# A change to a kernel

A Trainium2 kernel in raw Bass. Each change is traced through the code before it is run; then its result is given, and at the end why.

## The inputs

From the reference program:

~~~python
D_MODEL = 1024
BATCH = 1
SEQ = 1024
DEPTH = 1
HEAD_DIM = 128
ATTN_GROUPS = ((128, 1), (512, 4), (2048, 16))
N_GROUPS = 3
HEADS_PER_GROUP = 4
ATTN_QKV_W = N_GROUPS * HEADS_PER_GROUP * HEAD_DIM
ATTN_OUT = HEADS_PER_GROUP * HEAD_DIM
CONV_CH = 512
CONV_WIDTH = 31
N_MEM = 256
N_XHEADS = 4
XATTN_W = N_XHEADS * HEAD_DIM
N_BRANCH = 3
D_FF = 2816
FFN_CONV_WIDTH = 3
N_BUCKETS = 32
MAX_DISTANCE = 2048
N_REL_HEADS = N_GROUPS * HEADS_PER_GROUP
RMS_EPS = 1e-6
LN_EPS = 1e-5
N_IN = 3 * ATTN_QKV_W + 2 * CONV_CH + XATTN_W + N_BRANCH * D_MODEL
IN_SPLITS = (ATTN_QKV_W, 2 * ATTN_QKV_W, 3 * ATTN_QKV_W,
             3 * ATTN_QKV_W + CONV_CH, 3 * ATTN_QKV_W + 2 * CONV_CH,
             3 * ATTN_QKV_W + 2 * CONV_CH + XATTN_W)
kernel_name = "hybrid_gated_dilated_conformer_block"
_drawn_inputs = setup_inputs
def setup_inputs(seed: int = 0) -> dict:
    key = jax.random.key(seed)
    ks = iter(jax.random.split(key, 32))
    nrm = lambda shape, scale: scale * jax.random.normal(next(ks), shape, jnp.float32)
    L = DEPTH
    return {
        "x": nrm((BATCH, SEQ, D_MODEL), 1.0),
        "mem": nrm((BATCH, N_MEM, D_MODEL), 1.0),
        "rel_bias_table": nrm((N_BUCKETS, N_REL_HEADS), 0.2),
        "attn_norm_w": 1.0 + nrm((L, D_MODEL), 0.02),
        "w_in": nrm((L, D_MODEL, N_IN), D_MODEL ** -0.5),
        "b_gate": nrm((L, N_BRANCH * D_MODEL), 0.02),
        "q_norm_w": 1.0 + nrm((L, N_GROUPS, HEAD_DIM), 0.02),
        "k_norm_w": 1.0 + nrm((L, N_GROUPS, HEAD_DIM), 0.02),
        "w_attn_o": nrm((L, ATTN_OUT, D_MODEL), ATTN_OUT ** -0.5),
        "conv_dw_w": nrm((L, CONV_WIDTH, CONV_CH), CONV_WIDTH ** -0.5),
        "conv_dw_b": nrm((L, CONV_CH), 0.02),
        "conv_ln_w": 1.0 + nrm((L, CONV_CH), 0.02),
        "conv_ln_b": nrm((L, CONV_CH), 0.02),
        "w_conv_o": nrm((L, CONV_CH, D_MODEL), CONV_CH ** -0.5),
        "mem_norm_w": 1.0 + nrm((L, D_MODEL), 0.02),
        "w_mem_kv": nrm((L, D_MODEL, 2 * XATTN_W), D_MODEL ** -0.5),
        "xq_norm_w": 1.0 + nrm((L, HEAD_DIM), 0.02),
        "xk_norm_w": 1.0 + nrm((L, HEAD_DIM), 0.02),
        "w_cross_o": nrm((L, XATTN_W, D_MODEL), XATTN_W ** -0.5),
        "w_out": nrm((L, D_MODEL, D_MODEL), D_MODEL ** -0.5),
        "ffn_norm_w": 1.0 + nrm((L, D_MODEL), 0.02),
        "w_up": nrm((L, D_MODEL, 2 * D_FF), D_MODEL ** -0.5),
        "ffn_conv_w": nrm((L, FFN_CONV_WIDTH, 2 * D_FF), FFN_CONV_WIDTH ** -0.5),
        "ffn_conv_b": nrm((L, 2 * D_FF), 0.02),
        "w_down": nrm((L, D_FF, D_MODEL), D_FF ** -0.5),
    }
def setup_inputs(seed=0):
    import zlib
    import numpy as np
    out = dict(_drawn_inputs(seed))
    spreads = {}
    factors = {'rel_bias_table': 4.21,
     'attn_norm_w': 6.904,
     'b_gate': 8.0,
     'q_norm_w': 8.0,
     'k_norm_w': 8.0,
     'conv_dw_b': 22.068,
     'conv_ln_w': 33.485,
     'conv_ln_b': 35.491,
     'mem_norm_w': 8.0,
     'xq_norm_w': 8.0,
     'xk_norm_w': 8.0,
     'ffn_norm_w': 15.25,
     'ffn_conv_b': 15.006}
    for name, (base, spread) in spreads.items():
        noise = np.random.default_rng([zlib.crc32(name.encode()), seed]).standard_normal(out[name].shape)
        drawn = base * np.exp(spread * noise) if base else spread * noise
        out[name] = __import__('jax').numpy.asarray(drawn.astype(out[name].dtype))
    for name, factor in factors.items():
        out[name] = (out[name] * factor).astype(out[name].dtype)
    return out
~~~

## The kernel

This version passes the check below. Parts that the changes do not touch are left out, as marked.

~~~python
import math
from contextlib import ExitStack
import numpy as np
import concourse.bass as bass
from concourse import mybir
F32 = mybir.dt.float32
F32R = mybir.dt.float32r
ALU = mybir.AluOpType
ACT = mybir.ActivationFunctionType
AX = mybir.AxisListType
P = 128
S = 1024
D = 1024
NT = S // P
# ... lines 15 to 18 left out
NG = 3
# ... lines 20 to 25 left out
N_MEM = 256
MT = N_MEM // P
# ... lines 28 to 85 left out
def build(nc, x, mem, rel_bias_table, attn_norm_w, w_in, b_gate, q_norm_w, k_norm_w, w_attn_o, conv_dw_w,
# ... lines 87 to 93 left out
    with ctx:
# ... lines 95 to 99 left out
        whi = at("whi", RING * slot_bytes, [RING, CW], F32R)
        wlo = at("wlo", 2 * RING * slot_bytes, [RING, CW], F32R)
        ACTS = 3 * RING * slot_bytes
        act_hi = at("act_hi", ACTS, [KT, S], F32R)
        act_lo = at("act_lo", ACTS + KT * S * 4, [KT, S], F32R)
        SMALL = ACTS + 2 * KT * S * 4
        ident = at("ident", SMALL, [P])
        mirror_sb = at("mirror_sb", SMALL + 512, [P])
        vecs = at("vecs", SMALL + 1024, [NVECS])
        STATS = SMALL + 1024 + (NVECS * 4 + 31) // 32 * 32
        sumsq = at("sumsq", STATS, [NT])
        meansq = at("meansq", STATS + 32, [NT])
        rstd = at("rstd", STATS + 64, [2, NT])
        minus_half = at("minus_half", STATS + 128, [NT])
        softstat = at("softstat", STATS + 160, [4, 2, NH])
        recip_l = at("recip_l", STATS + 288, [2, NH])
        moments = at("moments", STATS + 320, [2, 8])
        ln_sums = at("ln_sums", STATS + 384, [6])
        row_stats = at("row_stats", STATS + 416, [3, NT + MT])
        row_sumsq, row_meansq, row_scale = (row_stats[:, i, :] for i in range(3))
        FREE = (STATS + 536 + 511) // 512 * 512
        psum = ctx.enter_context(nc.psum_tensor("psum", [P, 8, CW], F32))
        def banks(b, n=2):
            return psum[:, b:b + n, :].rearrange("p b c -> p (b c)")
        bias_lines = nc.dram_tensor("bias_lines", (NG, NH, LINE), F32).ap()
        group_out = [nc.dram_tensor(f"group_out{g}", (S, NH * HD + 2 * NH), F32).ap() for g in range(NG)]
        h_dram = nc.dram_tensor("h_scratch", (S, D), F32).ap()
        def sem(name):
            return ctx.enter_context(nc.semaphore(name))
        w_loaded = [sem(f"w_loaded{p}") for p in range(RING)]
        w_hi = sem("w_hi")
        w_lo = [sem("w_lo_even"), sem("w_lo_odd")]
        w_freed = sem("w_freed")
        def load_slot(sp, turn, pos, src):
            if not (isinstance(turn, int) and turn == 0):
                sp.wait_ge(w_lo[pos % 2], 4 * (turn - 1) + pos // 2 + 1)
            sp.dma_start(stage[:, pos, :], src).then_inc(w_loaded[pos], 16)
        def split_hi(act, turn, pos):
            act.wait_ge(w_loaded[pos], 16 * (turn + 1))
            if not (isinstance(turn, int) and turn == 0):
                act.wait_ge(w_freed, RING * (turn - 1) + pos + 1)
            nc.scalar.copy(whi[:, pos, :], stage[:, pos, :]).then_inc(w_hi, 1)
        def split_lo(dve, turn, pos):
            dve.wait_ge(w_hi, RING * turn + pos + 1)
            nc.vector.tensor_tensor(wlo[:, pos, :], stage[:, pos, :], whi[:, pos, :].bitcast(F32),
                              ALU.subtract).then_inc(w_lo[pos % 2], 1)
        def wait_slot(pe, turn, pos):
            pe.wait_ge(w_lo[pos % 2], 4 * turn + pos // 2 + 1)
        def splits_act(act, turn, first=0, end=RING):
            for pos in range(first, end):
                split_hi(act, turn, pos)
        def splits_dve(dve, turn, first=0, end=RING):
            for pos in range(first, end):
                split_lo(dve, turn, pos)
        def piece(w, k, col):
            return w[k * P:(k + 1) * P, col:col + CW]
        sources = []
        for col in (0, CW):
            sources.append([piece(w_mem_kv, k, col) for k in range(KT)])
        for g in range(NG):
            for col in (COL_K, COL_V, COL_Q):
                sources.append([piece(w_in, k, col + g * CW) for k in range(KT)])
        for col in (COL_GLU, COL_VAL, COL_XQ):
            sources.append([piece(w_in, k, col) for k in range(KT)])
        for b, gate in enumerate((2, 1, 0)):
            pieces = []
            for j in range(2):
                pieces += [piece(w_in, k, COL_GATE + gate * D + j * CW) for k in range(KT)]
                pieces += [piece(w_branch_o[b], k, j * CW) for k in range(FT)]
            sources += [pieces[i * RING:(i + 1) * RING] for i in range(3)]
        for j in range(2):
            sources.append([piece(w_out, k, j * CW) for k in range(KT)])
        def load_turns(sp, first, last):
            for turn in range(first, last):
                for pos in range(RING):
                    load_slot(sp, turn, pos, sources[turn][pos])
        def three(pe, dst, lhs, rhs, first, last):
            nc.tensor.matmul(dst, lhs[1], rhs[0], start=first, stop=False, skip_group_check=True)
            nc.tensor.matmul(dst, lhs[0], rhs[1], start=False, stop=False, skip_group_check=True)
            return nc.tensor.matmul(dst, lhs[0], rhs[0], start=False, stop=last, skip_group_check=True)
# ... lines 180 to 193 stand in the diff
            for k in range(KT):
                if first:
                    wait_slot(pe, turn, k)
                mm = three(pe, psum[:, gemm_bank(index), :], lhs(k), (whi[:, k, :], wlo[:, k, :]), k == 0, k == KT - 1)
                if last:
                    mm.then_inc(w_freed, 1)
                elif k == KT - 1:
                    mm.then_inc(gemm_done, 1)
                if between:
                    between(k)
        def wait_gemm(eng, index):
            if index < 2 * MT:
                chunk, last = index // MT, index % MT == MT - 1
            else:
                chunk, last = 2 + (index - 2 * MT) // NT, (index - 2 * MT) % NT == NT - 1
            if chunk < BASE_GLU // RING:
                turn = chunk
            elif chunk == BASE_GLU // RING:
                turn = BASE_CROSS // RING
            else:
                turn = BASE_WOUT // RING + chunk - BASE_GLU // RING - 1
            if last:
                eng.wait_ge(w_freed, RING * (turn + 1))
            else:
                eng.wait_ge(gemm_done, index + 1 - chunk)
        def act_tile(tokens):
            return lambda k: (act_hi[:, k, tokens], act_lo[:, k, tokens])
        def group_tile(g, t):
            def pick(a, k):
                if g == 0:
                    return a[:, k, t * P:(t + 1) * P]
                if g == 1:
                    r, b = t // 2, t % 2
                    return a[:, k, r + b * 4 * P:r + (b + 1) * 4 * P - 3:4]
                return a[:, k, t:t + 8 * P - 7:8]
            return lambda k: (pick(act_hi, k), pick(act_lo, k))
        row_ss = sem("row_ss")
        row_ms = sem("row_ms")
        row_rstd = sem("row_rstd")
        row_scaled = sem("row_scaled")
        row_tr = sem("row_tr")
        row_hi = sem("row_hi")
        row_lo = sem("row_lo")
        class Rows:
            def __init__(self, before, rows, junk, tiles, batch, wcol, hi, lo, stat=0, banks=lambda b: (4, 5, 6, 7)):
                self.rows, self.junk, self.tiles, self.batch, self.wcol = rows, junk, tiles, batch, wcol
                self.hi, self.lo, self.stat, self.banks = hi, lo, stat, banks
                self.tile0 = before.tile0 + before.tiles if before else 0
                self.batch0 = before.batch0 + before.tiles // before.batch if before else 0
                self.bank0 = before.bank0 + before.tiles // before.batch * KT if before else 0
            def bank(self, b, k):
                return self.banks(b)[k % 4]
        def rows_act_squares(act, r, which, ready):
            for t in which:
                ready(act, t)
                if r.tile0 + t >= 1:
                    act.wait_ge(row_ss, r.tile0 + t)
                nc.scalar.activation(r.junk[:], r.rows[:, t, :], ACT.Square,
                                     accum_out=row_sumsq[:, r.stat + t:r.stat + t + 1]).then_inc(row_ss, 1)
        def rows_pool(pool, r, b):
            s = slice(r.stat + b * r.batch, r.stat + (b + 1) * r.batch)
            pool.wait_ge(row_ss, r.tile0 + (b + 1) * r.batch)
            nc.gpsimd.tensor_scalar(row_meansq[:, s], row_sumsq[:, s], 1.0 / D, RMS_EPS, ALU.mult,
                                    ALU.add).then_inc(row_ms, 1)
            pool.wait_ge(row_ms, r.batch0 + b + 1)
            nc.gpsimd.tensor_tensor(row_scale[:, s], row_meansq[:, s], minus_half[:, 0:r.batch],
                                    ALU.pow).then_inc(row_rstd, 1)
        def rows_dve_scale(dve, r, b):
            dve.wait_ge(row_rstd, r.batch0 + b + 1)
            for t in range(b * r.batch, (b + 1) * r.batch):
                nc.vector.tensor_scalar(r.rows[:, t, :], r.rows[:, t, :], row_scale[:, r.stat + t:r.stat + t + 1],
                                        None, ALU.mult).then_inc(row_scaled, 1)
        def rows_pe_bank(pe, r, b, k):
            n = r.bank0 + b * KT + k
            if n >= 4:
                pe.wait_ge(row_lo, n - 3)
            if r.bank(b, k) < 2:
                pe.wait_ge(gemm_freed, io + 2 * NT)
            for i in range(r.batch):
                mm = nc.tensor.transpose(psum[:, r.bank(b, k), i * P:(i + 1) * P],
# ... lines 274 to 291 left out
        mem_rows = at("mem_rows", FREE + 4096, [MT, D])
# ... lines 293 to 304 left out
        MEM_KV = [("mk_hi", [NH, N_MEM]), ("mk_lo", [NH, N_MEM]), ("mv_hi", [MT, CW]), ("mv_lo", [MT, CW])]
        new_kv = [at("new_" + name, FREE + 74752 + i * 4096, shape, F32R) for i, (name, shape) in enumerate(MEM_KV)]
        kv_dram = [nc.dram_tensor(name, [P] + shape, F32).ap() for name, shape in MEM_KV]
        mr = Rows(None, mem_rows, x_junk, MT, MT, V_MEM_NORM, mem_hi, mem_lo, NT)
# ... lines 309 to 343 left out
        hn_sq = sem("hn_sq")
        hn_ss = sem("hn_ss")
# ... lines 346 to 349 left out
        hn_lo = sem("hn_lo")
# ... lines 351 to 360 left out
        o_read = sem("o_read")
# ... lines 362 to 369 left out
        def norm_act_square(act, n, index, sq):
# ... lines 371 to 373 left out
            nc.scalar.activation(sq[:], psum[:, gemm_bank(index), :], ACT.Square).then_inc(hn_sq, 1)
# ... lines 375 to 385 left out
        def norm_dve_scale(dve, n, index, qn):
# ... lines 387 to 389 left out
            nc.vector.tensor_tensor(qn[:].rearrange("p (h d) -> p h d", h=NH),
                                    psum[:, gemm_bank(index), :].rearrange("p (h d) -> p h d", h=NH),
                                    rstd[:, n % 2, 0:NH].unsqueeze(2).to_broadcast([P, NH, HD]),
                                    ALU.mult).then_inc(gemm_freed, 1)
        def norm_pe(pe, n, index, qn):
            pe.wait_ge(gemm_freed, index + 1)
            if n >= 1:
                pe.wait_ge(hn_lo, n)
            for h in range(NH):
                tr = nc.tensor.transpose(psum[:, norm_bank(n), h * HD:(h + 1) * HD], qn[:, h * HD:(h + 1) * HD], ident[:])
            tr.then_inc(hn_tr, 1)
        def norm_heads(n):
            return psum[:, norm_bank(n), :].rearrange("p (h t) -> p h t", h=NH)
# ... lines 403 to 407 left out
        def norm_dve_lo(dve, n, wcol, hi, lo):
            dve.wait_ge(hn_hi, n + 1)
            nc.vector.scalar_tensor_tensor(lo, norm_heads(n), vecs[:, wcol:wcol + 1], hi.bitcast(F32), ALU.mult,
                                           ALU.subtract).then_inc(hn_lo, 1)
        def values_hi(act, n, index, hi):
            wait_gemm(act, index)
            nc.scalar.copy(hi, psum[:, gemm_bank(index), :]).then_inc(v_hi_done, 1)
        def values_lo(dve, n, index, hi, lo):
            dve.wait_ge(v_hi_done, n + 1)
            nc.vector.tensor_tensor(lo, psum[:, gemm_bank(index), :], hi.bitcast(F32), ALU.subtract).then_inc(gemm_freed, 1)
        mem_tiles = [lambda k, t=t: (mem_hi[:, k, t * P:(t + 1) * P], mem_lo[:, k, t * P:(t + 1) * P])
                     for t in range(MT)]
        def key_cols(a, t):
            return a[:, :, t * P:(t + 1) * P]
        def memory_stage():
# ... lines 423 to 438 left out
            def scalar(act):
                rows_act_squares(act, mr, range(MT), lambda e, t: e.wait_ge(mem_loaded, 16))
# ... lines 441 to 449 left out
                for k in range(KT):
                    if k == 4:
                        values_hi(act, 0, MT, new_kv[2][:, 0, :])
# ... lines 453 to 458 left out
                values_hi(act, 1, MT + 1, new_kv[2][:, 1, :])
# ... lines 460 to 466 left out
            def vector(dve):
# ... lines 468 to 492 left out
                values_lo(dve, 0, MT, new_kv[2][:, 0, :], new_kv[3][:, 0, :])
# ... lines 494 to 497 left out
                values_lo(dve, 1, MT + 1, new_kv[2][:, 1, :], new_kv[3][:, 1, :])
                copy_line(2)
                rows_dve_scale(dve, xr, 1)
            def tensor(pe):
                pe.wait_ge(ident_loaded, 16)
                pe.wait_ge(row_scaled, MT)
# ... lines 504 to 536 left out
                token_gemm(pe, MT, 1, mem_tiles[0], True, False, lambda k: between_values(0, k))
                bias_line(1)
                token_gemm(pe, MT + 1, 1, mem_tiles[1], False, True, lambda k: between_values(1, k))
# ... lines 540 to 547 left out
        mv = [at("mv_hi", FREE + 40960, [MT, CW], F32R), at("mv_lo", FREE + 45056, [MT, CW], F32R)]
# ... lines 549 to 596 left out
        class Tile:
            def __init__(self, kind, g, t, i):
                self.kind, self.g, self.t = kind, g, t
                self.index = 2 * MT + i
                self.turn = BASE_CROSS // RING if kind == "X" else BASE_ATT // RING + i // NT
                self.n = MT + 2 * NT * g + (NT if kind == "Q" else 0) + t
                self.v = MT + NT * g + t
                self.a = NT * g + t
                self.prev = kind == "Q" and (t > 0 if g == 0 else t % 2 == 1 if g == 1 else False)
# ... lines 606 to 609 left out
                self.paired = kind == "Q"
                self.low_bank = 6 if kind == "Q" and g == NG - 1 else gemm_bank(self.index)
                self.narrow = kind == "Q" and self.width == P
                self.sq, self.qn, self.qT, self.sc, self.pt = (
                    (x_sq, x_qn, x_qT, x_sc, x_pt) if kind == "X" else (sq, qn, qT, sc, pt))
        tiles = []
        for g in range(NG):
            for kind in "KVQ":
                tiles += [Tile(kind, g, t, len(tiles) + t) for t in range(NT)]
        tiles += [Tile("X", NG, t, len(tiles) + t) for t in range(NT)]
        N_TILES = len(tiles)
        NARROW = [tl.a for tl in tiles if tl.narrow]
        assert tiles[NT - 1].index == 2 * MT + NT - 1
        A_Q = NG * NT
        A_ALL = A_Q + NT
        GROUP_TILES = range(0, N_TILES - NT)
        CROSS_TILES = range(N_TILES - NT, N_TILES)
        def tile_of(part, i, kinds):
            return tiles[i] if i in part and tiles[i].kind in kinds else None
# ... lines 629 to 637 left out
        def pair_bank(tl, h):
            return psum[:, tl.low_bank if h < 2 else 7, h % 2 * 2 * P:(h % 2 + 1) * 2 * P].rearrange(
                "p (z d) -> p z d", z=2)
        def pair_parts(tl):
            halves = (psum[:, b, :].rearrange("p (h z d) -> p h z d", h=2, z=2) for b in (tl.low_bank, 7))
            return [(half[:, :, 0, :], half[:, :, 1, :]) for half in halves]
        def two(pe, dst, one, both, other, first, last):
            nc.tensor.matmul(dst, one, both, start=first, stop=False, skip_group_check=True)
            return nc.tensor.matmul(dst[:, 0, :], other, both[:, 0, :], start=False, stop=last, skip_group_check=True)
# ... lines 647 to 658 left out
        def feature_half(pe, bank, slots, acts, f, half, first, last, done, between=None):
            for k, s in enumerate(slots):
                turn, pos = s // RING, s % RING
                if first:
                    wait_slot(pe, turn, pos)
                mm = three(pe, psum[:, bank + half, :],
                           (whi[:, pos, f * P:(f + 1) * P], wlo[:, pos, f * P:(f + 1) * P]),
                           (acts[0][:, k, half * CW:(half + 1) * CW], acts[1][:, k, half * CW:(half + 1) * CW]),
                           k == 0, k == len(slots) - 1)
                if last:
                    mm.then_inc(w_freed, 1)
                elif half == 1 and k == len(slots) - 1:
                    mm.then_inc(done, 1)
                if between:
                    between(k)
        def wait_feature(eng, done, n):
            chunk, gate = n // 4, done is gate_done
            if n % 4 < 3:
                eng.wait_ge(done, n + 1 - chunk)
            elif chunk == 0:
                eng.wait_ge(w_freed, BASE_GLU + (1 if gate else 2) * RING)
            else:
                b, j = (chunk - 1) // 2, (chunk - 1) % 2
                eng.wait_ge(w_freed, BASE_BRANCH + b * SLOTS_BRANCH + j * 12 + (8 if gate else 12))
        act_pair = (act_hi, act_lo)
        def gate_features(pe, before, slots, step=None, start=0):
            for f in range(start, 4):
                n = before + f
                if n >= 2:
                    pe.wait_ge(sig_done, n - 1)
                for half in range(2):
                    feature_half(pe, n % 2 * 2, slots, act_pair, f, half, f == 0 and half == 0,
                                 f == 3 and half == 1, gate_done,
                                 step and (lambda k, base=(2 * f + half) * KT: step(base + k)))
        def value_features(pe, before, slots, acts):
            for f in range(4):
                n = before + f
                if n >= 2:
                    pe.wait_ge(prod_done, n - 1)
                for half in range(2):
                    feature_half(pe, 4 + n % 2 * 2, slots, acts, f, half, f == 0 and half == 0,
                                 f == 3 and half == 1, val_done)
        PAD = CONV_W - 1
        u = at("u", FREE + 65536, [FT, S + 32])
        acc = at("acc", FREE + 65536 + FT * (S + 32) * 4, [S])
        pad_set = sem("pad_set")
        conv_done = sem("conv_done")
        turn_glu = BASE_GLU // RING
        glu_slots = range(BASE_GLU, BASE_GLU + RING)
        def conv_weight(f, tap):
            return vecs[:, V_DW + f * CONV_W + tap:V_DW + f * CONV_W + tap + 1]
        acc_odd = at("acc_odd", FREE + 65536 + FT * (S + 32) * 4 + 4096, [S])
        conv_taps = [[(f, tap) for tap in reversed(range(CONV_W))] for f in range(FT)]
        def in_turn(a, b):
            return [step for pair in zip(a, b) for step in pair]
        HEAD = 7
        REST = CONV_W - HEAD
        conv_list = (conv_taps[0][:HEAD] + in_turn(conv_taps[0][HEAD:], conv_taps[1][:REST])
                     + in_turn(conv_taps[1][REST:], conv_taps[2][:HEAD]) + in_turn(conv_taps[2][HEAD:], conv_taps[3][:REST])
                     + conv_taps[3][REST:])
        N_CONV = len(conv_list)
        assert sorted(conv_list) == sorted(sum(conv_taps, []))
        conv_sum = [acc[:], acc_odd[:], acc[:], acc_odd[:]]
        def conv_step(dve, n):
            f, tap = conv_list[n]
            w, total, src = conv_weight(f, tap), conv_sum[f], u[:, f, tap:tap + S]
            if tap < CONV_W - 1 and (f, tap + 1) in conv_list:
                dve.wait_ge(conv_done, conv_list.index((f, tap + 1)) + 1)
            if tap == CONV_W - 1:
                dve.wait_ge(pad_set, 1)
                dve.wait_ge(prod_done, f + 1)
                if f == 1:
                    dve.wait_ge(sig_done, 3)
                if f >= 2:
                    dve.wait_ge(conv_done, conv_list.index((f - 2, 0)) + 1)
                step = nc.vector.tensor_scalar(total, src, w, vecs[:, V_DW_B + f:V_DW_B + f + 1], ALU.mult, ALU.add)
            else:
                step = nc.vector.scalar_tensor_tensor(u[:, f, 0:S] if tap == 0 else total, src, w, total,
                                                      ALU.mult, ALU.add)
            step.then_inc(conv_done, 1)
        conv_steps = iter(range(N_CONV))
# ... lines 740 to 746 stand in the diff
                    tl = tiles[i]
                    if i == NT // 2:
# ... lines 749 to 760 stand in the diff
                        between = lambda k: None if k % 2 else rows_pe_bank(pe, xr, 1, (i - 2) * 4 + k // 2)
                    token_gemm(pe, tl.index, tl.turn, tl.lhs, tl.t == 0, tl.last, between)
                    if tl.kind == "V" and tl.t == 0:
                        pe.wait_ge(bias_loaded, 16 * (tl.g + 1))
                        if tl.g >= 1:
                            pe.wait_ge(s_read, NT * tl.g)
                        for j in range(2):
                            mm = nc.tensor.matmul(psum[:, 3 + j, :], mirror_sb[:],
                                                  hankel[:, 2 * j:2 * j + 2, :].rearrange("p h c -> p (h c)"),
                                                  start=True, stop=True)
# ... lines 771 to 780 stand in the diff
                    filler(j)
                tl = tile_of(part, i - 1, "KQX")
# ... lines 783 to 791 stand in the diff
                    pe.wait_ge(hn_lo, tl.n + 1)
                    if tl.kind == "Q":
                        if tl.a >= 1:
                            pe.wait_ge(s_read, tl.a)
                        if tl.t == 0:
                            pe.wait_ge(bias_ready, tl.g + 1)
                        c0 = (tl.t - tl.prev) * P
                        keys = [k[:, :, c0:c0 + tl.width] for k in kT]
                    else:
                        if tl.t == 0:
                            pe.wait_ge(s_read, tl.a)
                            pe.wait_ge(kv_loaded, 16 * 4)
                            pe.wait_ge(prod_done, FT)
                        else:
                            pe.wait_ge(p_done, tl.a)
                        keys = [k[:] for k in mkT]
                    for h in range(NH):
                        dst = banks(3)[:, h * 2 * P:(h + 1) * 2 * P]
                        if tl.narrow:
                            mm = two(pe, dst.rearrange("p (z d) -> p z d", z=2), tl.qT[0][:, h, :],
                                     k_both[:, :, h, c0:c0 + P], tl.qT[1][:, h, :], True, True)
                        else:
                            mm = three(pe, dst[:, 0:tl.width], (tl.qT[0][:, h, :], tl.qT[1][:, h, :]),
                                       (keys[0][:, h, :], keys[1][:, h, :]), True, True)
                    mm.then_inc(s_done, 1)
                tl = tile_of(part, i - 3, "QX")
                if tl:
                    if tl.kind == "Q":
                        pe.wait_ge(p_done, tl.a + 1)
                    else:
                        pe.wait_ge(p_scaled, tl.t + 1)
                    if tl.a >= 1:
                        pe.wait_ge(pt_lo_done, tl.a)
                    for h in range(NH):
                        for kt in range(tl.width // P):
                            c = (h * tl.width // P + kt) * P
                            tr = nc.tensor.transpose(banks(5)[:, c:c + P], tl.sc[:, h, kt * P:(kt + 1) * P], ident[:])
                    tr.then_inc(tp_done, 1)
                tl = tile_of(part, i - 4, "QX")
                if tl:
                    pe.wait_ge(pt_lo_done, tl.a + 1)
                    if tl.kind == "X" and tl.t:
# ... lines 834 to 839 stand in the diff
                            probs = [half[:, c:c + P] for half in tl.pt]
                            ends = j == 0, j == tl.width // P - 1
                            if tl.paired:
                                dst = pair_bank(tl, h)
                                mm = two(pe, dst, probs[0], v_both[:, :, tl.t - tl.prev + j, h * HD:(h + 1) * HD],
                                         probs[1], *ends)
                                continue
                            if tl.kind == "Q":
                                vals = [half[:, tl.t - tl.prev + j, h * HD:(h + 1) * HD] for half in vT]
                                lhs, rhs = probs, vals
                            else:
                                vals = [half[:, j, h * HD:(h + 1) * HD] for half in mv]
                                lhs, rhs = vals, probs
                            mm = three(pe, psum[:, 7, h * HD:(h + 1) * HD], lhs, rhs, *ends)
                    mm.then_inc(o_done, 1)
        def tiles_act(act, part, at_tail):
            first, end = part[0], part[-1] + 1
            for i in range(first, end + 5):
                tl = tile_of(part, i, "KVQX")
                if tl:
                    if 2 <= i <= 3:
                        rows_act_hi(act, xr, 1, range(4 * i - 8, 4 * i - 4))
                    if tl.last:
                        splits_act(act, tl.turn + 1, 0, RING - 1)
                    if tl.kind == "V":
                        if tl.t == 0 and tl.g:
                            act.wait_ge(o_done, tl.a)
                        values_hi(act, tl.v, tl.index, vT[0][:, tl.t, :])
                    else:
                        norm_act_square(act, tl.n, tl.index, tl.sq)
                    if tl.last:
                        splits_act(act, tl.turn + 1, RING - 1)
                tl = tile_of(part, i - 1, "K")
                if tl:
                    free = (s_done, NT * tl.g if tl.t else NT * (tl.g - 1) + 2) if tl.g else None
                    norm_act_hi(act, tl.n, V_KNORM + tl.g, key_cols(kT[0], tl.t), free)
                tl = tile_of(part, i - 1, "QX")
                if tl:
                    norm_act_hi(act, tl.n, tl.qcol, tl.qT[0][:], (s_done, tl.a) if tl.a else None)
                tl = tile_of(part, i - 2, "QX")
                if tl:
                    act.wait_ge(m_done, tl.a + 1)
                    src = tl.sc
                    if tl.kind == "X":
                        act.wait_ge(tp_done, tl.a)
                        src = heads_scores
                    for h in range(NH):
                        e = nc.scalar.activation(tl.sc[:, h, 0:tl.width], src[:, h, 0:tl.width], ACT.Exp,
                                                 bias=softstat[:, tl.a % 4, 1, h:h + 1],
                                                 accum_out=softstat[:, tl.a % 4, 0, h:h + 1])
                    e.then_inc(p_done, 1)
                tl = tile_of(part, i - 3, "QX")
                if tl:
                    act.wait_ge(tp_done, tl.a + 1)
                    if tl.a >= 1:
                        act.wait_ge(o_done, tl.a)
                    c = NH * tl.width
                    nc.scalar.copy(tl.pt[0][:, 0:c], banks(5)[:, 0:c]).then_inc(pt_hi_done, 1)
                tl = tile_of(part, i - 2, "X")
                if tl:
                    act.wait_ge(l_recip, tl.t + 1)
                    for h in range(NH):
                        e = nc.scalar.activation(tl.sc[:, h, :], tl.sc[:, h, :], ACT.Copy,
                                                 scale=recip_l[:, tl.a % 2, h:h + 1])
                    e.then_inc(p_scaled, 1)
                tl = tile_of(part, i - 5, "Q")
                if tl:
                    act.wait_ge(o_read, 2 * tl.a + 2)
                    dst = rows_of(tl)
                    act.dma_start(dst[:, 0:CW], ob[:, tl.t % 2, :]).then_inc(o_stored[tl.t % 2], 16)
                    act.dma_start(dst[:, CW:], softstat[:, tl.a % 4, :, :].rearrange(
                        "p a h -> p (a h)")).then_inc(o_stored[tl.t % 2], 16)
                tl = tile_of(part, i - 4, "Q")
                if tl:
                    act.wait_ge(o_done, tl.a + 1)
                    if tl.a >= 2:
                        act.wait_ge(o_stored[tl.a % 2], per_tile * (tl.a // 2))
                    for b, (main, _) in enumerate(pair_parts(tl)):
                        copied = nc.scalar.copy(pair_dst(tl)[:, 2 * b:2 * b + 2, :], main)
                    copied.then_inc(o_read, 1)
                tl = tile_of(part, i - 4, "X")
# ... lines 921 to 925 left out
                if i == end + 2:
                    at_tail()
        def tiles_pool(pool, part):
            for tl in (tiles[i] for i in part):
                if tl.kind != "V":
                    norm_pool(pool, tl.n)
        def tiles_dve(dve, part, free_time):
            first, end = part[0], part[-1] + 1
            for i in range(first, end + 4):
                tl = tile_of(part, i, "KVQX")
                if tl:
# ... lines 937 to 940 left out
                    if tl.kind == "V":
# ... lines 942 to 946 left out
                    if tl.kind == "V" and tl.t == 1:
# ... lines 948 to 950 left out
                tl = tile_of(part, i - 1, "K")
                if tl:
                    norm_dve_lo(dve, tl.n, V_KNORM + tl.g, key_cols(kT[0], tl.t), key_cols(kT[1], tl.t))
                tl = tile_of(part, i - 1, "QX")
                if tl:
                    norm_dve_lo(dve, tl.n, tl.qcol, tl.qT[0][:], tl.qT[1][:])
                tl = tile_of(part, i - 2, "QX")
                if tl:
# ... lines 959 to 962 left out
                    if tl.kind == "Q":
# ... lines 964 to 977 left out
                tl = tile_of(part, i, "KQX")
# ... lines 979 to 981 left out
                tl = tile_of(part, i - 2, "X")
# ... lines 983 to 985 left out
                tl = tile_of(part, i - 3, "QX")
# ... lines 987 to 991 left out
                tl = tile_of(part, i - 4, "Q")
                if tl:
                    dve.wait_ge(o_read, 2 * tl.a + 1)
# ... lines 995 to 997 left out
                    total.then_inc(o_read, 1)
                free_time()
                tl = tile_of(part, i - 4, "X")
# ... lines 1001 to 1005 left out
                tl = tile_of(part, i, "KVQ")
# ... lines 1007 to 1015 left out
        def attention_stage():
            def sync(sp):
# ... lines 1018 to 1043 left out
                sp.wait_ge(hn_lo, MT)
                sp.wait_ge(gemm_freed, 2 * MT)
# ... lines 1046 to 1059 left out
            def tensor(pe):
                def glu_gates(j):
                    feature_half(pe, j // 2 * 2, glu_slots, act_pair, j // 2, j % 2, j == 0, False, gate_done)
                tiles_pe(pe, GROUP_TILES, glu_gates)
            def scalar(act):
# ... lines 1065 to 1067 left out
                tiles_act(act, GROUP_TILES, first_sigmoid)
            def gpsimd(pool):
                tiles_pool(pool, GROUP_TILES)
            def vector(dve):
                tiles_dve(dve, GROUP_TILES, lambda: None)
            return sync, tensor, scalar, gpsimd, vector
        def glu_stage():
# ... lines 1075 to 1080 left out
            def tensor(pe):
                gate_features(pe, 0, glu_slots, start=2)
                pe.wait_ge(o_read, 2 * A_Q)
# ... lines 1084 to 1324 left out
        def branch_stage(b, gate):
# ... lines 1326 to 1356 left out
            def gate_sigmoid(act, f):
# ... lines 1358 to 1361 left out
                elif b == 0 and f < 4:
# ... lines 1363 to 1441 left out
        io = 2 * MT + N_TILES
# ... lines 1443 to 1547 left out
        def t_dve_sum(dve, i, q):
# ... lines 1549 to 1556 left out
            elif i == 2:
# ... lines 1558 to 1561 left out
            elif i == 3:
# ... lines 1563 to 1596 left out
        def up_slot(i, part, ahead=False):
            return u_next[part][:, i - 1] if ahead else (u_hi, u_lo)[part][:, i - 1]
        def up_act_hi(act, U, half_U, par, i, ahead=False):
# ... lines 1600 to 1607 left out
            elif not first:
# ... lines 1609 to 1614 left out
        def up_dve_sum(dve, U, half_U, par, s):
# ... lines 1616 to 1623 left out
            elif s == 1:
                dve.wait_ge(up_sum, 4 * U + 1)
                ins = nc.vector.tensor_tensor(u_sums[:, 1], u_sums[:, 0], up_block(par, 1), ALU.subtract)
            elif s == 2:
# ... lines 1628 to 1737 left out
        def w_out_stage():
# ... lines 1739 to 1771 left out
            def scalar(act):
# ... lines 1773 to 1777 left out
                for t in range(NT):
# ... lines 1779 to 1782 left out
                    act.wait_ge(gemm_freed, io + NT + t + 1)
# ... lines 1784 to 1792 left out
            def vector(dve):
# ... lines 1794 to 1796 left out
                def first_pairs(step):
# ... lines 1798 to 1800 left out
                    elif step in (4, 5, 6, 7):
                        for i in ((1, 2), (6, 7), (5, 3), (4,))[step - 4]:
                            up_dve_lo(dve, 0, 0, i)
                    elif step in (NT, NT + 1):
# ... lines 1805 to 1807 left out
                for j in range(2):
                    for t in range(NT):
# ... lines 1810 to 1818 left out
                        nc.vector.tensor_tensor(h_rows[:, t, cols], psum[:, n % 2, :], h_rows[:, t, cols],
                                                ALU.add).then_inc(gemm_freed, 1)
# ... lines 1821 to 1830 left out
        DOWN_ORDER = (2, 1, 7, 6, 4, 5, 3)
# ... lines 1832 to 1870 left out
        def a_sum(dve, step):
# ... lines 1872 to 1878 left out
            elif p == 6:
# ... lines 1880 to 1882 left out
            elif p == 5:
# ... lines 1884 to 1913 left out
        def up_stage():
# ... lines 1915 to 1932 left out
            def tensor(pe):
                pe.wait_ge(gemm_freed, io + 2 * NT - 1)
                pe.wait_ge(row_lo, hr.bank0 + 3)
                up_pe_1(pe, 0, 0)
                pe.wait_ge(gemm_freed, io + 2 * NT)
# ... lines 1938 to 2070 left out
        def down_stage():
# ... lines 2072 to 2141 left out
            def quadrant(q):
                r, c = divmod(q - 1, 2)
# ... lines 2144 to 2147 left out
            PRODUCT = {2: (BANKS_E, True, None, 1), 1: (BANKS_A, True, None, 1), 7: (BANKS_E, True, 0, 4),
# ... lines 2149 to 2177 left out
            def vector(dve):
                def add_product(n):
# ... lines 2180 to 2182 left out
                    for t in range(4):
# ... lines 2184 to 2187 left out
                        earlier = [m for m in range(n) if PRODUCT[DOWN_ORDER[m]][3] == q]
                        if earlier:
                            dve.wait_ge(out_ready, 4 * earlier[-1] + t + 1)
# ... lines 2191 to 2243 left out
~~~

## The check

Each version is built for the chip and then run in the instruction-level simulator with its race detector on. The run must end, and the outputs must be finite and agree with the reference within bounds. A version can fail by a data race, a semaphore race, a deadlock, NaN or inf, wrong values, a read of memory that it has not written, or a refusal by the build. The simulator fills memory that was never written with NaN and refuses most reads of bytes that still belong to an earlier tile. The race detector takes semaphore waits and drains, with what follows from them, as order. Queue order serves between TensorE's matmuls and transposes, except in the row-tile case below; on another engine it does not order a compute instruction's write after an earlier compute instruction's read, whatever the distance. It also counts as data races, when nothing orders them, two engines on one PSUM bank and 32-partition quadrant, reads included; two matmuls from different row tiles of one tiling mode into one bank and quadrant; and two Pool instructions in which different Q7 cores both read or both write the same 16 partitions, the cores being counted from each operand's start partition. A wait on an engine's compute instruction covers its earlier compute instructions. Most reads of SBUF or PSUM bytes last written under another tensor's name are refused, padding included.

## Change 1, to the kernel above

~~~diff
--- before.py
+++ after.py
@@ -180,14 +180,15 @@
         gemm_done = sem("gemm_done")
         gemm_freed = sem("gemm_freed")
         def in_turn_of_three(i):
-            return i < 3 * NT * NG
+            g, pos = divmod(i, 3 * NT)
+            return g < NG - 1 and pos >= 2 * NT or 0 < g < NG and pos < 4
         def gemm_bank(index):
             i = index - 2 * MT
-            return (i) % 3 if i >= 0 and in_turn_of_three(i) else index % 2
+            return (i + 2) % 3 if in_turn_of_three(i) else index % 2
         def norm_bank(n):
             g, t = divmod(n - MT, 2 * NT)
             i = 3 * NT * g + t + (NT if t >= NT else 0)
-            return (i + 2) % 3 if n >= MT and in_turn_of_three(i) else 2
+            return (i + 4) % 3 if in_turn_of_three(i + 1) else 2
         def token_gemm(pe, index, turn, lhs, first, last, between=None):
             if index >= 2:
                 pe.wait_ge(gemm_freed, index - 1)
@@ -740,7 +741,25 @@
         def conv(dve, count):
             for _, n in zip(range(count), conv_steps):
                 conv_step(dve, n)
+        bank_waits = {}
+        bank_user = {2: (hn_lo, MT)}
+        def use_bank(what, i, b, freed):
+            if b in bank_user:
+                bank_waits[what, i] = bank_user[b]
+            bank_user[b] = freed
+        for i in range(3 * NT * NG + 4):
+            if i < 3 * NT * NG:
+                use_bank("gemm", i, gemm_bank(tiles[i].index), (gemm_freed, tiles[i].index + 1))
+            tl = tile_of(GROUP_TILES, i - 1, "KQ")
+            if tl:
+                use_bank("norm", i - 1, norm_bank(tl.n), (hn_lo, tl.n + 1))
+            tl = tile_of(GROUP_TILES, i - 4, "Q")
+            if tl:
+                use_bank("out", i - 4, tl.low_bank, (o_read, 2 * tl.a + 2))
         def tiles_pe(pe, part, filler):
+            def wait_bank(what, i):
+                if (what, i) in bank_waits:
+                    pe.wait_ge(*bank_waits[what, i])
             first, end = part[0], part[-1] + 1
             for i in range(first, end + 4):
                 if i < end:
@@ -749,12 +768,7 @@
                         pe.wait_ge(row_lo, xr.bank0 + 2 * KT)
                     if tl.kind == "X" and tl.t == 0:
                         pe.wait_ge(sig_done, FT - 1)
-                    if in_turn_of_three(i):
-                        other = tiles[i - 2] if i >= 2 else None
-                        if other and other.kind != "V":
-                            pe.wait_ge(hn_lo, other.n + 1)
-                        elif tile_of(part, i - 6, "Q"):
-                            pe.wait_ge(o_read, 2 * tiles[i - 6].a + 2)
+                    wait_bank("gemm", i)
                     between = None
                     if 2 <= i <= 3:
                         pe.wait_ge(row_scaled, xr.tile0 + NT)
@@ -771,10 +785,7 @@
                         mm.then_inc(bias_flipped, 1)
                 else:
                     j = i - end
-                    if in_turn_of_three(end - 1):
-                        if j < 2:
-                            pe.wait_ge(hn_lo, tiles[end - 2 + j].n + 1)
-                    elif j == 2:
+                    if j == 2:
                         pe.wait_ge(hn_lo, tiles[end - 1].n + 1)
                     if j == 3:
                         pe.wait_ge(p_done, tiles[end - 1].a + 1)
@@ -783,9 +794,7 @@
                 if tl:
                     if tl.kind == "X" and tl.t == 0:
                         pe.wait_ge(sig_done, FT)
-                    earlier = tile_of(part, i - 5, "QX")
-                    if earlier and earlier.paired and earlier.low_bank < 3:
-                        pe.wait_ge(o_read, 2 * earlier.a + 2)
+                    wait_bank("norm", i - 1)
                     norm_pe(pe, tl.n, tl.index, tl.qn)
                 tl = tile_of(part, i - 2, "QX")
                 if tl:
@@ -834,6 +843,7 @@
                         pe.wait_ge(b_lo, tl.t)
                     elif tl.a >= 1:
                         pe.wait_ge(o_read, 2 * tl.a)
+                    wait_bank("out", i - 4)
                     for h in range(NH):
                         for j in range(tl.width // P):
                             c = (h * tl.width // P + j) * P
~~~

### Trace

1. The hunks, in order.
 - `in_turn_of_three`, `gemm_bank` and `norm_bank`: which steps rotate over PSUM banks 0-2, with new offsets. The guards `i >= 0 and` and `n >= MT and` go away.
 - New table `bank_waits`, built with `bank_user = {2: (hn_lo, MT)}`: records (semaphore, value) per "gemm", "norm" and "out" step.
 - `tiles_pe`, gemm: the wait on `tiles[i - 2]` or `tiles[i - 6]` becomes `wait_bank("gemm", i)`.
 - Tail: only `j == 2` waits on `hn_lo`.
 - Norm: the `o_read` wait on `earlier` becomes `wait_bank("norm", i - 1)`.
 - Out: `wait_bank("out", i - 4)` is added.

2. The rotating steps, with NT = 8 and NG = 3. `g < NG - 1 and pos >= 16 or 0 < g < NG and pos < 4` gives i = 16..27 and 40..51 for group tiles. Cross tiles (i = 72..79) have g = 3, so neither clause holds, and they keep `index % 2` and norm bank 2. Other group tiles also use i % 2, since index = i + 4.

3. Middle trip, i = 20. Gemm 20 takes bank 22 % 3 = 1. Norm 19 takes 23 % 3 = 2. Out 16 uses `gemm_bank` of tile 16, 18 % 3 = 0. Gemm 19 sat in bank 0 too; can out 16 overwrite it early? `norm_pe` for tile 19 comes first in the step with `pe.wait_ge(gemm_freed, index + 1)`, so DVE has read gemm 19, and DVE's scaling follows the square in the norm chain. The table repeats that wait for the out step.
 At step 21 gemm takes bank 2, last used by norm 19: wait (hn_lo, n + 1). Norm 20 takes bank 0, last used by out 16: (o_read, 2a + 2). These are the removed waits again.

4. Entering at 16: gemm 16 in bank 0 follows gemm 14, freed by `gemm_freed` at its index + 1. Norm 16 at step 17 takes 20 % 3 = 2, after norm 7 there, and the table gives its `hn_lo`. Gemm 18 takes 20 % 3 = 2 and waits for norm 16.

5. Leaving at 28. Step 27: gemm 27 in bank 2, norm 26 in bank 0, out 23 in bank 1. Step 28: gemm 28 in bank 0 waits for norm 26; norm 27 uses bank 2 because `in_turn_of_three(28)` is false, the very bank of gemm 27. `norm_pe` waits for that gemm to be freed before it writes. Step 29: gemm 29 in bank 1 waits for out 23's `o_read`. Steps 40 and 52 have the same residues (24 is a multiple of 3 and of 2).

6. Can these waits form a cycle? Gemm i+1 waits for `hn_lo` of i-1. On ScalarE, `norm_act_hi` for i-1 sits in iteration i, after work that needs gemm i at most, which PE has already issued. For K tile 25 it also needs `s_done` 8, produced in step 25 by tile 23's scores, before gemm 27 waits. The `o_read` of out i-4 needs ScalarE's iteration i: its exp needs the scores of i-2 and its copy the transposes of i-3, both issued in step i. No cycle appears in the printed lines.

7. The tail. Gemms 70 and 71 are in banks 0 and 1; norms 70 and 71 both in bank 2. `glu_gates(0)` writes bank 0 at step 72, after norm 70 at step 71 waited for gemm 70 to be freed. `glu_gates(1)` writes bank 1 after norm 71 waited for gemm 71. `glu_gates(2)` writes bank 2 after the `j == 2` wait on tile 71's `hn_lo`. Out tiles of group 2 use `low_bank` 6, outside these. The reduced tail wait therefore suffices.

8. Names: `tiles`, `tile_of` and `GROUP_TILES` exist before the table, and the keys for cross steps are simply absent; the deleted code put no such wait there either, as `paired` and the rotation did not apply to X.

9. The memory tiles: does anything call the bank functions below zero? `gemm_bank(index)` with index 0..3 gives i = -4..-1. `divmod(-4, 24)` is (-1, 20) and `divmod(-1, 24)` is (-1, 23). The first clause, `g < NG - 1 and pos >= 2 * NT`, is true for g = -1. So the memory gemms move from banks 0, 1, 0, 1 to (i + 2) % 3 = 1, 2, 0, 1.
 Norm 0: `divmod(-2, 16)` = (-1, 14), i = -24 + 14 + 8 = -2, `in_turn_of_three(-1)` is true, bank 2 % 3 = 2. Norm 1: i = -1, `in_turn_of_three(0)` is false, bank 2.
 Key gemm 1 and the transposes of norm 0 now share bank 2. Before the change no memory gemm touched bank 2.

10. What orders them? `norm_pe(pe, 0, 0, qn)` waits only for `gemm_freed` 1, the release of gemm 0. The n >= 1 wait does not apply, and `wait_bank` lives in `tiles_pe`, which the memory stage's printed lines do not use. Gemm 1 is read by `norm_act_square` and by `norm_dve_scale`, whose increment is the second `gemm_freed`. `token_gemm` of index 2 waits for `index - 1` = 1 only; the wait for 2 comes at index 3.
 If norm 0 is issued inside or before `between_values(0, k)`, its writes can meet ScalarE's read of gemm 1 in bank 2. The Trainium skill's PSUM page says two engines on one bank and quadrant at once is a collision, and that the hardware does not arbitrate. If norm 0 is issued before gemm 1, gemm 1 overwrites it instead, again without an `hn_lo` wait.

11. Could another wait cover it? Gemm 2 takes `wait_slot(pe, 1, k)`, a DVE increment, so it covers DVE instructions before that split. If DVE's scale of key tile 1 preceded the split that PE last waited on, the transposes would be ordered. That placement is in the omitted lines 468-492, and the call of norm 0 is in 504-536. `tiles_act`, the visible counterpart, splits positions 0..6 of the next turn ahead of the last tile's square, so the early slots would not give the cover if the memory stage is built alike.

12. The other memory moves are harmless: index 3 in bank 1 follows index 0 behind `gemm_freed` 2. Group gemm 4 in bank 0 follows index 2 behind 3. Group gemm 5 in bank 1 follows index 3 behind 4. Norm 1 follows norm 0 behind `hn_lo` 1.

13. Weighing: the group rotation closes at every boundary. The open fault is the dropped guard, which puts memory key gemm 1 into the bank of norm 0 with no bank wait in any printed line. The forecast is an unordered bank 2 access in the memory stage, reported as a data race ahead of any wrong value. The doubt that remains is an accidental order through the omitted weight-split lines.

Verdict before the run: it fails with a data race (chance of passing: 35 in 100).

### Result

The version failed with a data race.

~~~text
PsumBankConflict: PSUM bank conflict (core 0): PE WRITE(psum) and the earlier Activation READ(psum) both use PSUM bank 2, partitions 0-31, and nothing orders them: the earlier instruction is Activation instruction #32 and engine PE is only synchronized with Activation instructions through #25.
Prior Instruction I-9959 : ACT Activation wait:S[hn_ss]>=1 out=[dt.float32@mem_sq_79_set:[[512, 128], [1, 512]]] in=[dt.float32@psum_set+1024:[[4096, 128], [1, 512]], 0, 1, 0] func=ActivationFunctionType.Square  update:S[hn_sq]++1
Current Instruction I-1330 :  PE Matmult wait:S[gemm_freed]>=1 out=[dt.float32@psum_set+1024:[[4096, 128], [1, 128]]] in=[dt.float32@ident_54_set:[[128, 128], [1, 128]], dt.float32@mem_qn_78_set:[[512, 128], [1, 128]]] start_tensor_calc=True stop_tensor_calc=True is_transpose=True tile_size=(128, 128) tile_position=(0, 0) 
~~~

## Trying a fix

Steps 9 and 10 found this. The message's Square reading `psum_set+1024` is key gemm 1's, in bank 2; the transpose into bank 2 is norm 0's, behind only `gemm_freed` >= 1. The first clause of `in_turn_of_three` must reject g = -1.

~~~diff
--- before.py
+++ after.py
@@ -182,5 +182,5 @@
         def in_turn_of_three(i):
             g, pos = divmod(i, 3 * NT)
-            return g < NG - 1 and pos >= 2 * NT or 0 < g < NG and pos < 4
+            return 0 <= g < NG - 1 and pos >= 2 * NT or 0 < g < NG and pos < 4
         def gemm_bank(index):
             i = index - 2 * MT
~~~

Memory gemms 0 to 3 return to banks 0, 1, 0, 1, and both memory norms stay in bank 2, since `in_turn_of_three` is now false at -1 too. Group steps keep 16..27 and 40..51, so the table and its waits do not change. The group boundaries were never reached by the failing run; recounting them at 16, 28, 40, 52 and the tail shows every bank reuse ordered. The remaining risk is a left-out user of banks 0 to 2. Chance of passing: 88 in 100.

The patched version passed the check.

The pass confirms that keeping the memory gemms in banks 0 and 1 removes the reported conflict. It cures the fault by placement: it adds no wait and gives up no part of the rotation. The pass fits the recounted boundaries, but tested no other order of the left-out lines. The patched version was not run on a chip.

## Why change 1 failed

The deciding rule, in the check's text and on the Trainium skill's PSUM page, is that two engines may not access one bank and quadrant unordered. Before the change, the removed guard `i >= 0 and` kept memory gemms out of bank 2, so norm 0 needed no wait for gemm 1. The page says that an overlap raises an error and spoils reads. The failing version leaves a chip open to that overlap, but it was not run on one.

The trace in hindsight. The forecast was right, and by the real cause. Steps 9 and 10 decided it, and their bank numbers hold.

Steps 10 and 11 rested on omitted lines for where norm 0 is issued and whether the weight splits give cover. The result settles both: the read of gemm 1 came first, so the transpose came after gemm 1, and no split wait had ordered PE behind that read. The message does not name the VectorE read of gemm 1 named in step 10. The pass of the patched version agrees with the group rotation and its waits as steps 3 to 8 traced them.

To carry over. When a rewritten bank-selection function drops its lower-bound guards, evaluate it for the callers with negative indices, including Python's floor `divmod`, and check whether those callers have the bank waits given to the others.
